# A change to a kernel

A Trainium2 kernel in raw Bass. Each change is traced through the code before it is run; then its result is given, and at the end why.

## The inputs

From the reference program:

~~~python
D_MODEL = 2048
BATCH = 1
SEQ = 256
DEPTH = 1
N_ATTN_HEADS = 8
HEAD_DIM = 128
ATTN_WIDTH = N_ATTN_HEADS * HEAD_DIM
POOL_WIDTH = D_MODEL - ATTN_WIDTH
POOL_WINDOWS = (2, 4, 8, 16)
N_POOL_GROUPS = len(POOL_WINDOWS)
POOL_GROUP_DIM = POOL_WIDTH // N_POOL_GROUPS
MIX_WIDTH = ATTN_WIDTH + POOL_WIDTH
IN_PROJ_WIDTH = 3 * ATTN_WIDTH + POOL_WIDTH
MOBA_BLOCK = 256
MOBA_TOPK = 3
Q_CHUNK = 32
ROT_DIM = HEAD_DIM // 4
ROPE_THETA = 500000.0
D_FF = 5632
EPS = 1e-6
NEG_INF = -1e30
MAX_POS_OFFSET = 1024
kernel_name = "hymba_moba_pool_macaron_layer"
_drawn_inputs = setup_inputs
def setup_inputs(seed: int = 0) -> dict:
    key = jax.random.key(seed)
    ks = jax.random.split(key, 20)
    f32 = jnp.float32
    def normal(k, shape, fan_in):
        return jax.random.normal(k, shape, f32) * (fan_in ** -0.5)
    def gain(k, shape):
        return 1.0 + 0.02 * jax.random.normal(k, shape, f32)
    x = jax.random.normal(ks[0], (BATCH, SEQ, D_MODEL), f32)
    offsets = jax.random.randint(ks[1], (BATCH, 1), 0, MAX_POS_OFFSET, dtype=jnp.int32)
    positions = (jnp.arange(SEQ, dtype=jnp.int32)[None, :] + offsets).astype(jnp.int32)
    return {
        "x": x,
        "positions": positions,
        "norm_ffn1": gain(ks[2], (DEPTH, D_MODEL)),
        "w1_gate": normal(ks[3], (DEPTH, D_MODEL, D_FF), D_MODEL),
        "w1_up": normal(ks[4], (DEPTH, D_MODEL, D_FF), D_MODEL),
        "w1_down": normal(ks[5], (DEPTH, D_FF, D_MODEL), D_FF),
        "norm_mix": gain(ks[6], (DEPTH, D_MODEL)),
        "w_in": normal(ks[7], (DEPTH, D_MODEL, IN_PROJ_WIDTH), D_MODEL),
        "pool_w": normal(ks[8], (DEPTH, N_POOL_GROUPS, POOL_GROUP_DIM, POOL_GROUP_DIM), POOL_GROUP_DIM),
        "pool_scale": 1.0 + 0.1 * jax.random.normal(ks[9], (DEPTH, POOL_WIDTH), f32),
        "w_out": normal(ks[10], (DEPTH, MIX_WIDTH, D_MODEL), MIX_WIDTH),
        "norm_ffn2": gain(ks[11], (DEPTH, D_MODEL)),
        "w2_gate": normal(ks[12], (DEPTH, D_MODEL, D_FF), D_MODEL),
        "w2_up": normal(ks[13], (DEPTH, D_MODEL, D_FF), D_MODEL),
        "w2_down": normal(ks[14], (DEPTH, D_FF, D_MODEL), D_FF),
        "norm_final": gain(ks[15], (D_MODEL,)),
    }
def setup_inputs(seed=0):
    import zlib
    import numpy as np
    out = dict(_drawn_inputs(seed))
    spreads = {}
    factors = {'norm_ffn1': 6.471, 'norm_mix': 5.027, 'norm_ffn2': 8.0, 'norm_final': 2.747}
    for name, (base, spread) in spreads.items():
        noise = np.random.default_rng([zlib.crc32(name.encode()), seed]).standard_normal(out[name].shape)
        drawn = base * np.exp(spread * noise) if base else spread * noise
        out[name] = __import__('jax').numpy.asarray(drawn.astype(out[name].dtype))
    for name, factor in factors.items():
        out[name] = (out[name] * factor).astype(out[name].dtype)
    return out
~~~

## The kernel

This version passes the check below. Parts that the changes do not touch are left out, as marked.

~~~python
from contextlib import ExitStack
import numpy as np
import concourse.bass as bass
from concourse import mybir
F32 = mybir.dt.float32
F32R = mybir.dt.float32r
I32 = mybir.dt.int32
ALU = mybir.AluOpType
ACT = mybir.ActivationFunctionType
AX_X = mybir.AxisListType.X
P = 128
D = 2048
S = 256
FF = 5632
HEADS = 8
HD = 128
AW = HEADS * HD
WINDOWS = (2, 4, 8, 16)
GROUPS = len(WINDOWS)
# ... lines 20 to 24 left out
KT = D // P
FT = FF // P
SB = 4
QCOLS = SB * P
GATE_SBS = FF // QCOLS
PIECE_K = 2
SB_PIECES = KT // PIECE_K
BY_TILE = 2
GROUP_COLS = 2 * P
RAW_SLOTS = 4
SPLIT_SLOTS = 4
TURN = 2 * RAW_SLOTS
# ... lines 37 to 40 left out
GATE_TURNS = 2 * GATE_SBS * SB_PIECES // TURN
FFN_TURNS = GATE_TURNS + ROW_PIECES // TURN
MID_TURNS = 12
MID_TURN = FFN_TURNS
MID_PIECES = MID_TURNS * TURN
U0, W0 = 48, 64
# ... lines 47 to 50 left out
    + tuple((b, kc) for b in (K0, Q1, K1, V1) for kc in range(4))
ROW_ENDS = (14, 16, 24, 32, 40, 48)
QK_BLOCKS, V_BLOCKS = (Q0, K0, Q1, K1), (V0, V1)
U_PIECES = 4
U_GROUPS = (3, 2, 1, 0)
U_BANKS = (6, 0, 6, 0)
# ... lines 57 to 69 stand in the diff
DOWN_BANKS = (0, 2, 0, 2)
FEED_AT, SQUARE_AT, ADD_AT = 6, 7, 3
TURN_H_AT, TURN_STEPS, ROUND_AT, SILU_AT = 4, 8, 12, 12
BLOCK_FEED_AT = 13
LAST_TURN_AT, LAST_FEED_AT = 4, 12
SQ = 32
TAIL_PIECES = 4
SCALED_BY_ACT = (slice(0, QCOLS), slice(QCOLS, 2 * QCOLS))
SCALED_BY_DVE = (slice(2 * QCOLS, 3 * QCOLS), slice(3 * QCOLS, D))
# ... lines 79 to 85 left out
def layer_kernel(nc, x, positions, norm_ffn1, w1_gate, w1_up, w1_down, norm_mix, w_in, pool_w,
                 pool_scale, w_out, norm_ffn2, w2_gate, w2_up, w2_down, norm_final,
                 c_ident, c_mask, c_ratio, c_freq, out):
    with ExitStack() as ctx:
        place = [(nc.sbuf_base + 31) // 32 * 32]
        def at(name, shape, dt, offset=None):
            size = 4
            for n in shape[1:]:
                size *= n
            if offset is None:
                offset = place[0]
                place[0] += (size + 31) // 32 * 32
            return nc.alloc_sbuf_tensor_at(name, shape, dt, offset=offset)
        xr = at("xr", [P, 2, D], F32)
        act_at = place[0]
        act = at("act", [P, KT, 2 * S], F32R)
        h_at = place[0]
# ... lines 103 to 107 left out
        r_row = at("r_row", [P, S], F32)
        ones = at("ones", [P, P], F32)
        ident = at("ident", [P, P], F32)
        gains = at("gains", [P, 3 * KT + 8], F32)
# ... lines 112 to 116 left out
        turned = at("turned", [P, SB, S], F32, h_at + (FT - SB) * 2 * S * 4)
        last_turned = at("last_turned", [P, SB, S], F32, act_at)
        last_block = at("last_block", [P, SB, S], F32, h_at + (FT - SB) * 2 * S * 4)
        x_block = at("x_block", [P, SB, S], F32, act_at + 12 * 2 * S * 4)
        out_rows = at("out_rows", [P, 2, D], F32, act_at)
        out_gain = at("out_gain", [P, D], F32, act_at + 2 * D * 4)
# ... lines 123 to 128 stand in the diff
        window = at("window", [P, 2, 2, S], F32)
        rope_tmp = at("rope_tmp", [P, 2, SB, ROT], F32, pool_at)
        pool_w_sb = at("pool_w_sb", [P, GROUPS, 2, 2 * P], F32)
        mask = at("mask", [P, 3 * P], F32)
        cos = at("cos", [P, 2, ROT], F32)
        sin = at("sin", [P, 2, ROT], F32)
        ratio = at("ratio", [P, GROUPS, 16], F32)
# ... lines 136 to 145 left out
        diag = at("diag", [P, 2, P], F32)
        assert place[0] <= h_at + FT * 2 * S * 4, place[0] - h_at
        place[0] = end
        gain_rows = at("gain_rows", [2 * KT + 8, P], F32, h_at + 16384)
        first_gain_rows = at("first_gain_rows", [KT, P], F32, h_at + 16384 + 4 * P)
        banks = ctx.enter_context(nc.psum_tensor("banks", [P, 8, 512], F32))
        def sem(name):
            return ctx.enter_context(nc.semaphore(name))
        x_landed = [sem(f"x_landed{j}") for j in range(KT // 2)]
# ... lines 155 to 161 left out
        mixconst_landed = sem("mixconst_landed")
        out_gain_landed = sem("out_gain_landed")
        hi_ready = sem("hi_ready")
        lo_ready = sem("lo_ready")
        piece_used = sem("piece_used")
# ... lines 167 to 189 left out
        row_ready = sem("row_ready")
# ... lines 191 to 197 left out
        qk_scaled = sem("qk_scaled")
        rope_step = sem("rope_step")
        qk_ready = sem("qk_ready")
        v_ready = sem("v_ready")
        u_ready = sem("u_ready")
        window_step = sem("window_step")
# ... lines 204 to 209 stand in the diff
        scores_ready = sem("scores_ready")
        scores_masked = sem("scores_masked")
        negmax_ready = sem("negmax_ready")
        exp_ready = sem("exp_ready")
        rowinv_ready = sem("rowinv_ready")
        probs_ready = sem("probs_ready")
# ... lines 216 to 221 left out
        row_scaled_dve = sem("row_scaled_dve")
        out_stored = sem("out_stored")
        ffns = [
            dict(gate=w1_gate, up=w1_up, down=w1_down, turn=0, sb=0, norm=0, added=0),
            dict(gate=w2_gate, up=w2_up, down=w2_down, turn=FFN_TURNS + MID_TURNS, sb=GATE_SBS,
# ... lines 227 to 232 stand in the diff
            def load(dst, src, turn, c, wait=True):
                if wait:
                    sp.wait_ge(lo_ready, turn * TURN + 2 * c - 2 * RAW_SLOTS + 2)
                sp.dma_start(dst, src).then_inc(raw_landed[c % RAW_SLOTS], 16)
            def load_wide(w, kc, col, turn, c, wait=True):
# ... lines 238 to 240 left out
            def load_group(g, half, c):
                load(raw[:, c % RAW_SLOTS, :].rearrange("p (t n) -> p t n", n=GROUP_COLS),
                     w_in[half * 8 * P:(half + 1) * 8 * P,
                          3 * AW + g * GROUP_COLS:3 * AW + (g + 1) * GROUP_COLS]
                     .rearrange("(t p) n -> p t n", p=P), MID_TURN, c)
# ... lines 246 to 249 left out
            def load_gate_up_by_block(f):
                for c, (part, kc) in enumerate(BY_BLOCK):
                    load_wide(f[part], kc, 0, f["turn"], c)
            def load_start():
# ... lines 254 to 271 left out
                for n, g in enumerate((norm_mix, norm_ffn2)):
                    sp.dma_start(gain_rows[n * KT:(n + 1) * KT, :],
                                 g.rearrange("l (k p) -> (l k) p", p=P)).then_inc(const_landed, 16)
                sp.dma_start(gain_rows[2 * KT:2 * KT + 8, :],
# ... lines 276 to 279 left out
            def load_down(f):
                turn = f["turn"] + GATE_TURNS
                for c in range(ROW_PIECES // 2):
                    if f["turn"] and c == 10:
                        sp.wait_ge(piece_used, turn * TURN)
# ... lines 285 to 287 left out
            for f in ffns:
# ... lines 289 to 295 left out
                if f["turn"] == 0:
                    for c in range(4 * MID_TURNS):
                        sb, kc = c // 4, c % 4
                        if c < 24:
                            b, kc = ROW_ORDER[c]
                            load_wide(w_in, kc, ROW_COLS[b], MID_TURN, c)
                        elif c < 32:
                            load_group(U_GROUPS[(c - 24) // 2], c % 2, c)
                        else:
                            load_wide(w_out, W0_ORDER[kc], (sb - 8) * QCOLS, MID_TURN, c)
            for t in range(2):
                for n, cols in enumerate((SCALED_BY_DVE, SCALED_BY_ACT)):
# ... lines 308 to 310 left out
                for n, cols in enumerate((SCALED_BY_DVE, SCALED_BY_ACT)):
# ... lines 312 to 316 left out
        def _(pe):
            def multiply(turn, p, bank, tiles, width, operand):
                s = p % SPLIT_SLOTS
                pe.wait_ge(lo_ready, turn * TURN + p + 1)
                for b in range(width // P):
                    cols = [slice(j * width + b * P, j * width + (b + 1) * P)
                            for j in range(len(tiles))]
                    for j, k in enumerate(tiles):
                        pe.matmul(banks[:, bank + b, :], w_hi[:, s, cols[j]], operand[:, k, :],
                                  start=k == 0, stop=k == KT - 1, skip_group_check=True)
                    for j, k in enumerate(tiles):
                        mm = pe.matmul(banks[:, bank + b, 0:S], w_lo[:, s, cols[j]],
                                       operand[:, k, 0:S], start=False, stop=k == KT - 1,
                                       skip_group_check=True)
                mm.then_inc(piece_used, 1)
            def rows_of(t, s, bank, operand, tiles, first, last):
                dst = banks[:, bank + t, :]
                hi, lo = slice(t * P, (t + 1) * P), slice(S + t * P, S + (t + 1) * P)
                for j, k in enumerate(tiles):
                    w = slice(j * QCOLS, (j + 1) * QCOLS)
                    pe.matmul(dst, operand[:, k, hi], w_hi[:, s, w], start=k == first, stop=False)
                    pe.matmul(dst, operand[:, k, lo], w_hi[:, s, w], start=False, stop=False)
                    mm = pe.matmul(dst, operand[:, k, hi], w_lo[:, s, w], start=False,
                                   stop=k == last)
                return mm
            def multiply_rows(turn, p, bank, operand, tiles, first, last):
                pe.wait_ge(lo_ready, turn * TURN + p + 1)
                for t in range(2):
                    mm = rows_of(t, p % SPLIT_SLOTS, bank, operand, tiles, first, last)
                mm.then_inc(piece_used, 1)
            def early_sums(p, k, operand, part):
                s, w = p % SPLIT_SLOTS, slice(k % PIECE_K * QCOLS, (k % PIECE_K + 1) * QCOLS)
                for t in range(2):
                    half = slice(operand * S + t * P, operand * S + (t + 1) * P)
                    mm = pe.matmul(banks[:, GATE_BANK + t, :], act[:, k, half], part[:, s, w],
                                   start=k == 0 and operand == 0 and part is w_hi,
                                   stop=k == KT - 1 and operand == 1)
                return mm
            def piece_by_tile(p):
# ... lines 356 to 370 left out
                early_sums(p, second, 0, w_lo).then_inc(piece_used, 1)
            def early_piece(p):
# ... lines 373 to 381 left out
                for k in tiles:
                    mm = early_sums(p, k, 1, w_hi)
                mm.then_inc(piece_used, 1)
            def turn_pair(pair):
# ... lines 386 to 388 left out
                for i in range(2):
                    for t in range(2):
                        mm = pe.transpose(banks[:, 4 + pair % 4, i * S + t * P:i * S + (t + 1) * P],
                                          xr[:, t, (2 * pair + i) * P:(2 * pair + i + 1) * P],
                                          ident[:, :])
                mm.then_inc(x_turned, 1)
            def keep_busy(n):
                for _ in range(n):
                    pe.matmul(banks[:, 3, 0:P], ones[:, :], ones[:, :], start=True, stop=True)
            def gate_up(f, i, first):
# ... lines 399 to 405 left out
                for p in range(8):
# ... lines 407 to 414 left out
                    if first:
                        pe.wait_ge(act_ready, f["norm"] * KT + PIECE_K * (p + 1))
                    multiply_rows(turn, p, GATE_BANK, act, (2 * p, 2 * p + 1), 0, KT - 1)
                if not first:
                    pe.wait_ge(product_ready, fi)
                for p in range(8, 16):
                    multiply_rows(turn, p, UP_BANK, act, (2 * p - 16, 2 * p - 15), 0, KT - 1)
                    if fresh and p == 8:
                        pe.wait_ge(const_landed, 16 * 3)
                        pe.transpose(banks[:, 6, 0:2 * KT + 8], gain_rows[:, :],
                                     ident[0:2 * KT + 8, 0:2 * KT + 8]).then_inc(gains_turned, 1)
            def gate_up_by_block(f):
                for c, (part, kc) in enumerate(BY_BLOCK):
                    pe.wait_ge(act_ready, f["norm"] * KT + 4 * (kc + 1))
                    for n in (2 * kc, 2 * kc + 1):
                        multiply_rows(f["turn"], 2 * c + n % 2,
                                      GATE_BANK if part == "gate" else UP_BANK, act,
                                      (2 * n, 2 * n + 1), 0, KT - 1)
            def down(f):
                turn, sb = f["turn"] + GATE_TURNS, f["sb"] + GATE_SBS
                for p in range(ROW_PIECES):
# ... lines 436 to 444 left out
                    if nb == 0:
                        pe.wait_ge(h_ready, f["sb"] + (2 * n + 1) // SB + 1)
                    if f["turn"] == 0 or p < ROW_PIECES - TAIL_PIECES:
                        multiply_rows(turn, p, bank, h, tiles, 0, FT - 1)
                    else:
                        pe.wait_ge(lo_ready, turn * TURN + p + 1)
                        mm = rows_of(0, p % SPLIT_SLOTS, bank, h, tiles, 0, FT - 1)
                if f["turn"]:
                    mm.then_inc(tail_half, 1)
                    for p in range(ROW_PIECES - TAIL_PIECES, ROW_PIECES):
                        n = p % BLOCK_PIECES
                        mm = rows_of(1, p % SPLIT_SLOTS, DOWN_BANKS[3], h, (2 * n, 2 * n + 1), 0,
# ... lines 457 to 464 stand in the diff
                for t, (a, b) in enumerate(KEYS):
                    mm = pe.matmul(banks[:, 4 + hd % 2, a:b], qk[:, hd, t * P:(t + 1) * P],
                                   qk[:, HEADS + hd, 0:b - a], start=True, stop=True)
                mm.then_inc(scores_ready, 1)
            def head_turn(hd):
                pe.wait_ge(probs_ready, hd + 1)
                if hd == 0:
                    pe.wait_ge(qk_scaled, 3)
                else:
                    pe.wait_ge(probsT_ready, hd)
                for j in range(3):
                    mm = pe.transpose(banks[:, 2, j * P:(j + 1) * P],
                                      probs[:, hd % 2, j * P:(j + 1) * P], ident[:, :])
                mm.then_inc(probs_turned, 1)
            def head_values(hd):
                pe.wait_ge(probsT_ready, hd + 1)
# ... lines 481 to 510 stand in the diff
                for p in range(MID_PIECES):
                    if p < U0:
                        b, kc = ROW_ORDER[p // 2]
                        if b in (Q0, V0):
                            pe.wait_ge(act_ready, KT + 4 * (kc + 1))
                        elif b == K1:
                            pe.wait_ge(v_ready, 2)
                        elif b == V1:
# ... lines 519 to 526 stand in the diff
                            pe.wait_ge(qk_scaled, 4)
                        elif n == 0 and j == 1:
                            pe.wait_ge(v_ready, 4)
                        elif n == 0:
                            pe.wait_ge(u_read, j - 1)
                        multiply(MID_TURN, p, U_BANKS[j], range(4 * n, 4 * n + 4), GROUP_COLS, act)
                    else:
                        nb, n = (p - W0) // 8, p % 8
                        if n == 0:
                            if nb == 0:
                                pe.wait_ge(scores_masked, HEADS)
                            elif nb == 1:
                                pe.wait_ge(u_read, 3)
                            else:
                                pe.wait_ge(block_added, W_ADDED + 2 * (nb - 1))
                        k = 4 * W0_ORDER[n // 2] + PIECE_K * (n % 2)
                        if nb == 0:
                            if k < 8:
                                pe.wait_ge(attn_ready, k + 2)
# ... lines 546 to 561 stand in the diff
            pe.transpose(banks[:, 7, 0:KT], first_gain_rows[:, :],
                         ident[0:KT, 0:KT]).then_inc(gains_turned, 1)
            keep_busy(2)
            turn_pair(0)
            keep_busy(2)
            for f in ffns:
# ... lines 568 to 574 left out
        def _(act_e):
            def round_piece(turn, p, n, width, fresh=False):
# ... lines 577 to 579 left out
                elif p % 2 == 0:
                    act_e.wait_ge(raw_landed[(p // 2) % RAW_SLOTS], (turn + p // TURN + 1) * 16)
                if not (fresh and p < SPLIT_SLOTS):
                    act_e.wait_ge(piece_used, turn * TURN + p - SPLIT_SLOTS + 1)
                off = p % 2 * PIECE
                act_e.activation(w_hi[:, s, :], raw[:, (p // 2) % RAW_SLOTS, off:off + PIECE],
                                 ACT.Copy).then_inc(hi_ready, 1)
            def round_tile(p, k):
# ... lines 588 to 592 left out
                act_e.activation(w_hi[:, p, k * QCOLS:(k + 1) * QCOLS], raw[:, 0, off:off + QCOLS],
                                 ACT.Copy).then_inc((tile_hi_ready, hi_ready)[k], 1)
            def feed_tile(norm, k, src):
                act_e.activation(act[:, k, 0:S], src, ACT.Copy,
                                 scale=gains[:, norm * KT + k:norm * KT + k + 1])\
# ... lines 598 to 612 left out
            def scale_rows(s):
                act_e.wait_ge(piece_used, MID_TURN * TURN + ROW_ENDS[QK_BLOCKS[s]])
# ... lines 615 to 619 left out
                for t in range(2):
                    ins = act_e.activation(gu[:, t, :], banks[:, ROW_BANKS[QK_BLOCKS[s]] + t, :], ACT.Copy,
                                           scale=r_col[:, t:t + 1])
                ins.then_inc(qk_scaled, 1)
            def silu(turn, f, first):
                act_e.wait_ge(piece_used, turn * TURN + (14 if first and f["turn"] else TURN))
# ... lines 626 to 628 left out
                for t in range(2):
                    ins = act_e.activation(gu[:, t, :], banks[:, GATE_BANK + t, :], ACT.Silu,
                                           scale=r_col[:, t:t + 1])
                ins.then_inc(silu_ready, 1)
            def round_h(n, k, src):
                act_e.wait_ge(h_turned, n + 1)
                act_e.activation(h[:, bass.ds(k, SB), 0:S],
                                 src[:, :, :], ACT.Copy).then_inc(h_hi_ready, 1)
            def gate_up(f, i, first):
                turn, fi = f["turn"] + 2 * i, f["sb"] + i
                fresh = first and f["turn"] == 0
                for p in range(16):
# ... lines 641 to 645 left out
                    if fresh and p < 8:
                        act_e.wait_ge(x_turned, p + 1)
                        for j in range(2):
                            feed_tile(0, 2 * p + j, banks[:, 4 + p % 4, j * S:(j + 1) * S])
# ... lines 650 to 663 left out
                    if not first and p == ROUND_AT:
                        round_h(fi - 1, SB * i - SB, turned)
# ... lines 666 to 672 left out
            def down(f):
                turn, sb = f["turn"] + GATE_TURNS, f["sb"] + GATE_SBS
                for p in range(ROW_PIECES):
                    nb, n = p // BLOCK_PIECES, p % BLOCK_PIECES
                    round_piece(turn, p, PIECE_K, QCOLS)
                    if p == ROUND_AT:
                        round_h(sb - 1, FT - SB, last_turned)
                    if f["turn"] and p == 19:
                        act_e.wait_ge(ones_ready, 1)
                        act_e.activation(col_tmp[:, 1, :], ones[:, 0:2],
# ... lines 683 to 689 left out
            def last_rows(t):
# ... lines 691 to 702 left out
                for cols in SCALED_BY_ACT:
                    act_e.activation(out_rows[:, t, cols], out_rows[:, t, cols], ACT.Copy,
                                     scale=r_col[:, t:t + 1]).then_inc(row_scaled_act, 1)
            def middle():
                for p in range(MID_PIECES):
                    round_piece(MID_TURN, p, PIECE_K, QCOLS)
                    if p == 4:
                        for dst, src in (
                            (pool_w_sb[:, :, :, :], pool_w.rearrange("g (c p) d -> p g c d", p=P)),
                            (mask[:, 0:P], c_mask[:, 0:P]),
                            (mask[:, P:3 * P], c_mask[:, S:2 * S]),
                            (ratio[:, :, :], c_ratio.rearrange("p (g t) -> p g t", g=GROUPS)),
# ... lines 715 to 718 left out
                        ):
                            act_e.dma_start(dst, src).then_inc(mixconst_landed, 16)
# ... lines 721 to 733 left out
                    if p in (ROW_ENDS[V0] + 3, ROW_ENDS[V1] + 3):
                        vb = 0 if p == ROW_ENDS[V0] + 3 else 1
                        act_e.wait_ge(piece_used, MID_TURN * TURN + ROW_ENDS[V_BLOCKS[vb]])
                        act_e.wait_ge(r_ready, 2)
                        for t in range(2):
                            act_e.activation(v[:, t, vb * QCOLS:(vb + 1) * QCOLS],
                                             banks[:, ROW_BANKS[V_BLOCKS[vb]] + t, :], ACT.Copy,
                                             scale=r_col[:, t:t + 1]).then_inc(v_ready, 1)
                    if p in U_READ_AT:
                        j = U_READ_AT.index(p)
                        g, b = U_GROUPS[j], U_BANKS[j]
                        act_e.wait_ge(piece_used, MID_TURN * TURN + U0 + U_PIECES * (j + 1))
                        act_e.activation(u[:, 2 * g:2 * g + 2, :], banks[:, b:b + 2, S:2 * S],
                                         ACT.Copy).then_inc(half_copied, 1)
                    hd = (p - SCORES_AT - 5) // HEAD_STEP
                    if (p - SCORES_AT - 5) % HEAD_STEP == 0 and 0 <= hd < HEADS:
                        act_e.wait_ge(negmax_ready, hd + 1)
                        for t, (a, b) in enumerate(KEYS):
# ... lines 752 to 755 left out
                    hd = (p - TURN_AT - 4) // HEAD_STEP
                    if (p - TURN_AT - 4) % HEAD_STEP == 0 and 0 <= hd < HEADS:
                        act_e.wait_ge(probs_turned, hd + 1)
                        if hd >= 2:
                            act_e.wait_ge(values_ready, hd - 1)
                        act_e.activation(probsT[:, hd % 2, :], banks[:, 2, 0:3 * P],
                                         ACT.Copy).then_inc(probsT_ready, 1)
                    hd = (p - VALUES_AT - 4) // HEAD_STEP
                    if (p - VALUES_AT - 4) % HEAD_STEP == 0 and 0 <= hd < HEADS:
# ... lines 765 to 778 stand in the diff
                        if p % 8 == SQUARE_AT:
                            feed_block(2, nb - 1)
                            act_e.wait_ge(block_added, W_ADDED + 2 * nb)
                            square_block(2, nb - 1)
            act_e.dma_start(first_gain_rows[:, :], norm_ffn1.rearrange("l (k p) -> (l k) p", p=P))\
# ... lines 784 to 794 left out
        def _(dve):
            def split_piece(turn, p):
                s = p % SPLIT_SLOTS
                dve.wait_ge(hi_ready, turn * TURN + p + 1)
                off = p % 2 * PIECE
                dve.tensor_tensor(w_lo[:, s, :], raw[:, (p // 2) % RAW_SLOTS, off:off + PIECE],
                                  w_hi[:, s, :].bitcast(F32), ALU.subtract).then_inc(lo_ready, 1)
            def split_tile(p, k):
                dve.wait_ge((tile_hi_ready, hi_ready)[k], p + 1)
                w, off = slice(k * QCOLS, (k + 1) * QCOLS), p * PIECE + k * QCOLS
                dve.tensor_tensor(w_lo[:, p, w], raw[:, 0, off:off + QCOLS],
                                  w_hi[:, p, w].bitcast(F32),
                                  ALU.subtract).then_inc((tile_lo_ready, lo_ready)[k], 1)
            def feed_pair(norm, k, srcs):
                dve.wait_ge(act_hi_ready, norm * KT + k + 2)
                for j, src in enumerate(srcs):
                    dve.scalar_tensor_tensor(
                        act[:, k + j, S:2 * S], src, gains[:, norm * KT + k + j:norm * KT + k + j + 1],
                        act[:, k + j, 0:S].bitcast(F32), ALU.mult, ALU.subtract).then_inc(act_ready, 1)
# ... lines 814 to 816 left out
            def turn_squares(dst, src, first, count):
                for m in range(first, first + count):
                    i, j = m // SB, m % SB
                    rows, cols = slice(j * SQ, (j + 1) * SQ), slice(i * SQ, (i + 1) * SQ)
                    ins = dve.transpose(
                        dst[cols, :, :].rearrange("p k (t q) -> p k t q", t=2)[:, :, :, rows],
                        src[rows, :, :].rearrange("p t (k q) -> p k t q", k=SB)[:, :, :, cols])
                return ins
            def turn_block(nb, added, step, steps, dst=x_block):
                dve.wait_ge(block_added, added)
                ins = turn_squares(dst, xr[:, :, nb * QCOLS:(nb + 1) * QCOLS],
# ... lines 828 to 830 left out
            def mean_square(norm):
# ... lines 832 to 835 left out
                dve.tensor_scalar(r_col[:, :], col_tmp[:, 1, :], 1.0 / D, EPS, ALU.mult,
# ... lines 837 to 842 left out
            def inverse_root(n, cols):
# ... lines 844 to 846 left out
                step(dve.tensor_tensor(tmp, y, y, ALU.mult))
                step(dve.scalar_tensor_tensor(tmp, tmp, -0.5, ms, ALU.mult, ALU.mult))
                dve.scalar_tensor_tensor(ms, tmp, 1.5, y, ALU.add, ALU.mult).then_inc(r_ready, 1)
# ... lines 850 to 852 left out
            def product(n, turn):
                dve.wait_ge(piece_used, turn * TURN)
                dve.wait_ge(silu_ready, n + 1)
                for t in range(2):
                    ins = dve.scalar_tensor_tensor(gu[:, t, :], banks[:, UP_BANK + t, :],
                                                   r_col[:, t:t + 1], gu[:, t, :], ALU.mult, ALU.mult)
                ins.then_inc(product_ready, 1)
            def turn_h(n, dst, step):
                dve.wait_ge(product_ready, n + 1)
                ins = turn_squares(dst, gu, 2 * step, 2)
                if step == TURN_STEPS - 1:
                    ins.then_inc(h_turned, 1)
            def split_h(n, k, src):
                dve.wait_ge(h_hi_ready, n + 1)
                dve.tensor_tensor(h[:, bass.ds(k, SB), S:2 * S],
                                  src[:, :, :],
                                  h[:, bass.ds(k, SB), 0:S].bitcast(F32),
                                  ALU.subtract).then_inc(h_ready, 1)
            def add_block(nb, bank, weight, used):
                dve.wait_ge(piece_used, used)
                for t in range(2):
                    row = xr[:, t, nb * QCOLS:(nb + 1) * QCOLS]
                    dve.scalar_tensor_tensor(row, banks[:, bank + t, :], weight, row,
                                             ALU.mult, ALU.add).then_inc(block_added, 1)
            def gate_up(f, i, first):
                turn, fi = f["turn"] + 2 * i, f["sb"] + i
                fresh = first and f["turn"] == 0
                for p in range(16):
# ... lines 881 to 906 left out
                    if fresh and p == 11:
                        dve.wait_ge(gains_turned, 2)
                        dve.tensor_copy(gains[:, KT:3 * KT + 8],
                                        banks[:, 6, 0:2 * KT + 8]).then_inc(gains_ready, 1)
# ... lines 911 to 938 left out
            def gain_block(nb):
# ... lines 940 to 942 left out
                for t in range(2):
                    dve.tensor_tensor(out_rows[:, t, cols], xr[:, t, cols], out_gain[:, cols],
                                      ALU.mult).then_inc(block_gained, 1)
            def last_rows(t):
# ... lines 947 to 949 left out
                dve.scalar_tensor_tensor(row, banks[:, DOWN_BANKS[nb] + t, :], 0.5, row,
                                         ALU.mult, ALU.add).then_inc(block_added, 1)
# ... lines 952 to 954 left out
                dve.tensor_scalar(ms, block_sums[:, t, nb:nb + 1], 1.0 / D, early_mean[:, t:t + 1],
                                  ALU.mult, ALU.add).then_inc(meansq_ready, 1)
                inverse_root(4 + t, slice(t, t + 1))
# ... lines 958 to 960 left out
                dve.tensor_scalar(out_rows[:, t, third], out_rows[:, t, third], ms, None,
                                  ALU.mult).then_inc(row_scaled_dve, 1)
                dve.scalar_tensor_tensor(out_rows[:, t, last], xr[:, t, last], ms, out_gain[:, last],
                                         ALU.mult, ALU.mult).then_inc(row_scaled_dve, 1)
            def angles():
# ... lines 966 to 971 left out
                dve.wait_ge(mixconst_landed, 7 * 16)
                step(dve.tensor_copy(place_of_pos[:, :], pos[:, :]))
                for t in range(2):
                    step(dve.tensor_scalar(trig[:, 0, t, :], freq[:, 0, :], place_of_pos[:, t:t + 1],
                                           None, ALU.mult))
                step(dve.tensor_scalar(turns, ang, 1 / TWO_PI, ROUND_MAGIC, ALU.mult, ALU.add))
                step(dve.tensor_scalar(turns, turns, ROUND_MAGIC, None, ALU.subtract))
                step(dve.scalar_tensor_tensor(red, turns, -PI_A, ang, ALU.mult, ALU.add))
                step(dve.scalar_tensor_tensor(red, turns, -PI_B, red, ALU.mult, ALU.add))
                step(dve.scalar_tensor_tensor(red, turns, -PI_C, red, ALU.mult, ALU.add))
                step(dve.tensor_scalar(red, red, PI_32, -PI_32, ALU.min, ALU.max))
                step(dve.scalar_tensor_tensor(quarter, red, -1.0, red, ALU.mult, ALU.max))
                step(dve.tensor_scalar(quarter, quarter, -1.0, float(np.pi / 2), ALU.mult, ALU.add))
                assert n[0] == TRIG_STEPS
            def rotate(s):
                dve.wait_ge(qk_scaled, s + 1)
                if s == 0:
                    dve.wait_ge(trig_ready, 1)
                rot = gu[:, :, :].rearrange("p t (k q) -> p t k q", k=SB)[:, :, :, 0:ROT]
                half = ROT // 2
                by_head = lambda table, a, b: table[:, :, a:b].unsqueeze(2).to_broadcast(
                    [P, 2, SB, b - a])
                dve.tensor_tensor(rope_tmp[:, :, :, 0:half], rot[:, :, :, half:ROT],
                                  by_head(sin, 0, half), ALU.mult).then_inc(rope_step, 1)
                dve.tensor_tensor(rope_tmp[:, :, :, half:ROT], rot[:, :, :, 0:half],
                                  by_head(sin, half, ROT), ALU.mult).then_inc(rope_step, 1)
                dve.wait_ge(rope_step, 4 * s + 2)
                dve.tensor_tensor(rot, rot, by_head(cos, 0, ROT), ALU.mult).then_inc(rope_step, 1)
                dve.wait_ge(rope_step, 4 * s + 3)
                dve.tensor_tensor(rot, rot, rope_tmp[:, :, :, :], ALU.add).then_inc(rope_step, 1)
            def turn_qk(s, step):
# ... lines 1003 to 1005 left out
                ins = turn_squares(qk[:, k:k + SB, :], gu, first, min(3, 16 - first))
# ... lines 1007 to 1009 left out
            def near_window(g):
# ... lines 1011 to 1014 left out
                dve.wait_ge(u_ready, U_GROUPS.index(g) + 1)
                dve.wait_ge(pooled_hi_groups, 2)
# ... lines 1017 to 1025 left out
                step(dve.tensor_tensor(cur[:, :, 0:16], cur[:, :, 0:16],
                                       ratio[:, g, :].unsqueeze(1).to_broadcast([P, 2, 16]),
                                       ALU.mult))
                dve.scalar_tensor_tensor(own, cur, 1.0 / WINDOWS[g], own, ALU.mult,
                                         ALU.subtract).then_inc(pooled_lo_groups, 1)
            def middle():
                for p in range(MID_PIECES):
                    split_piece(MID_TURN, p)
                    if p == ADD_AT:
                        add_block(3, DOWN_BANKS[3], 0.5, MID_TURN * TURN)
# ... lines 1036 to 1042 left out
                    if p == 11:
                        dve.wait_ge(sines_ready, 2)
                        dve.tensor_tensor(sin[:, :, :], sin[:, :, :],
                                          freq[:, 1:2, :].to_broadcast([P, 2, ROT]),
                                          ALU.mult).then_inc(trig_ready, 1)
                        inverse_root(2, slice(0, 2))
                        for t in range(2):
                            ins = dve.tensor_scalar(diag[:, t, :], ident[:, :], r_col[:, t:t + 1], None,
                                                    ALU.mult)
                        ins.then_inc(diag_ready, 1)
                    for blk, begin in enumerate(ROTATE_AT):
                        if p == begin:
                            rotate(blk)
                        elif begin < p < begin + 7:
# ... lines 1057 to 1063 stand in the diff
                        us = u[:, 2 * g:2 * g + 2, :]
                        dve.wait_ge(half_copied, 1 + j)
                        dve.tensor_tensor(us, banks[:, b:b + 2, 0:S], us, ALU.add)\
                           .then_inc(u_read, 1)
                        dve.wait_ge(u_read, 1 + j)
                        dve.wait_ge(row_ready, 1)
                        dve.tensor_tensor(us, us, across(r_row[:, :], 2),
                                          ALU.mult).then_inc(u_ready, 1)
                    if p in NEAR_AT:
                        near_window(NEAR_AT[p])
                    hd = (p - SCORES_AT - 4) // HEAD_STEP
                    if (p - SCORES_AT - 4) % HEAD_STEP == 0 and 0 <= hd < HEADS:
                        if hd >= 2:
                            dve.wait_ge(probs_turned, hd - 1)
                        dve.wait_ge(scores_ready, hd + 1)
                        dve.scalar_tensor_tensor(
                            probs[:, hd % 2, 0:3 * P], banks[:, 4 + hd % 2, 0:3 * P], SCALE,
                            mask[:, 0:3 * P], ALU.mult, ALU.add).then_inc(scores_masked, 1)
                        dve.wait_ge(scores_masked, hd + 1)
                        for t, (a, b) in enumerate(KEYS):
# ... lines 1084 to 1087 left out
                    hd = (p - SCORES_AT - 5) // HEAD_STEP
                    if (p - SCORES_AT - 5) % HEAD_STEP == 0 and 0 <= hd < HEADS:
# ... lines 1090 to 1093 left out
                        for t, (a, b) in enumerate(KEYS):
                            row = probs[:, hd % 2, a:b]
                            ins = dve.tensor_scalar(row, row, rowinv[:, hd % 2, t:t + 1], None,
                                                    ALU.mult)
                        ins.then_inc(probs_ready, 1)
                    hd = (p - VALUES_AT - 5) // HEAD_STEP
                    if (p - VALUES_AT - 5) % HEAD_STEP == 0 and 0 <= hd < HEADS:
                        dve.wait_ge(attn_hi_ready, hd + 1)
# ... lines 1102 to 1117 stand in the diff
                        if p % 8 == ADD_AT:
                            add_block(nb - 1, W_BANKS[nb - 1], 1.0, MID_TURN * TURN + W0 + 8 * nb)
                        if 0 <= p % 8 - ADD_AT < 4:
                            turn_block(nb - 1, W_ADDED + 2 * nb, p % 8 - ADD_AT, 4)
                        if p % 8 == SQUARE_AT:
                            feed_block(2, nb - 1)
            dve.memset(ones[:, :], 1.0).then_inc(ones_ready, 1)
            dve.wait_ge(gains_turned, 1)
            dve.tensor_copy(gains[:, 0:KT], banks[:, 7, 0:KT]).then_inc(gains_ready, 1)
# ... lines 1127 to 1136 left out
        def _(pool):
            def far_windows():
# ... lines 1139 to 1143 left out
                for g in (3, 2):
                    pool.wait_ge(u_ready, U_GROUPS.index(g) + 1)
# ... lines 1146 to 1154 left out
                    step(pool.tensor_tensor(cur[:, :, 0:16], cur[:, :, 0:16],
                                            ratio[:, g, :].unsqueeze(1).to_broadcast([P, 2, 16]),
                                            ALU.mult))
                    step(pool.tensor_scalar(cur, cur, 1.0 / WINDOWS[g], None, ALU.mult))
                    pool.tensor_tensor(own, cur, own, ALU.subtract).then_inc(pooled_hi_groups, 1)
# ... lines 1160 to 1162 left out
QK_TILES = (0, HEADS, SB, HEADS + SB)
# ... lines 1164 to 1167 left out
def shape_constants():
# ... lines 1169 to 1176 left out
    return {
        "c_ident": np.eye(P, dtype=f),
        "c_mask": mask.astype(f),
        "c_ratio": np.broadcast_to(ratio.astype(f), (P, 16 * GROUPS)).copy(),
# ... lines 1181 to 1202 left out
~~~

## The check

Each version is built for the chip and then run in the instruction-level simulator with its race detector on. The run must end, and the outputs must be finite and agree with the reference within bounds. A version can fail by a data race, a semaphore race, a deadlock, NaN or inf, wrong values, a read of memory that it has not written, or a refusal by the build. The simulator fills memory that was never written with NaN and refuses most reads of bytes that still belong to an earlier tile. The race detector takes semaphore waits and drains, with what follows from them, as order. Queue order serves between TensorE's matmuls and transposes, except in the row-tile case below; on another engine it does not order a compute instruction's write after an earlier compute instruction's read, whatever the distance. It also counts as data races, when nothing orders them, two engines on one PSUM bank and 32-partition quadrant, reads included; two matmuls from different row tiles of one tiling mode into one bank and quadrant; and two Pool instructions in which different Q7 cores both read or both write the same 16 partitions, the cores being counted from each operand's start partition. A wait on an engine's compute instruction covers its earlier compute instructions. Most reads of SBUF or PSUM bytes last written under another tensor's name are refused, padding included.

## Change 1, to the kernel above

~~~diff
--- before.py
+++ after.py
@@ -57,13 +57,16 @@
 U_READ_AT = tuple(U0 + U_PIECES * (j + 1) + 3 for j in range(GROUPS))
 NEAR_AT = {65: 1, 67: 0}
 ROTATE_AT = (18, 28, 36, 44)
-SPREAD_AT, ROW_AT = 19, 24
+ROW_AT = 40
 W_BANKS = (4, 6, 4, 6)
 W0_ORDER = (0, 1, 3, 2)
 HEAD_STEP = 3
-SCORES_AT, TURN_AT, VALUES_AT = 36, 39, 43
+SCORES_AT, TURN_AT, VALUES_AT = 36, 39, 42
 KEYS = ((0, P), (P, 3 * P))
-POOL_HI_AT, POOL_LO_AT = 67, 68
+MIX_AT, MIXED_AT = 67, 71
+MIX_GROUPS, MIX_BANKS = (3, 2, 1, 0), (0, 6, 2, 0)
+MIX_WEIGHTS_AT = (60, 61)
+POOLED_AT = {67: (3, 2), 69: (1, 0)}
 GATE_BANK, UP_BANK = 0, 2
 BY_BLOCK = tuple((part, kc) for blocks in ((0, 1, 2), (3,)) for part in ("gate", "up")
                  for kc in blocks)
@@ -123,6 +126,9 @@
         end = place[0]
         place[0] = h_at + KT * 2 * S * 4
         qk = at("qk", [P, 2 * HEADS, S], F32)
+        mix_hi = at("mix_hi", [P, GROUPS, 2, 2 * P], F32R, h_at + KT * 2 * S * 4)
+        mix_lo = at("mix_lo", [P, GROUPS, 2, 2 * P], F32R, h_at + (KT + SB) * 2 * S * 4)
+        pooled = at("pooled", [P, 2 * GROUPS, 2 * S], F32R, act_at + SB * 2 * S * 4)
         v = at("v", [P, 2, AW], F32)
         u = at("u", [P, 2 * GROUPS, S], F32)
         pool_at = place[0]
@@ -204,6 +210,10 @@
         pool_step = sem("pool_step")
         pooled_hi_groups = sem("pooled_hi_groups")
         pooled_lo_groups = sem("pooled_lo_groups")
+        mix_hi_ready = sem("mix_hi_ready")
+        mix_lo_ready = sem("mix_lo_ready")
+        pooled_hi_ready = sem("pooled_hi_ready")
+        pooled_lo_ready = sem("pooled_lo_ready")
         pool_mixed = sem("pool_mixed")
         pool_mix_hi = sem("pool_mix_hi")
         pool_mix_ready = sem("pool_mix_ready")
@@ -227,6 +237,8 @@
                  norm=2, added=4 * ROW_BLOCKS),
         ]
         W_ADDED = 2 * ROW_BLOCKS
+        def mixed_sums(g, db):
+            return banks[:, MIX_BANKS[g] + db, 0:S]
         block = ctx.enter_context(nc.Block())
         @block.sync
         def _(sp):
@@ -457,8 +469,6 @@
                                      FT - 1)
                     mm.then_inc(tail_half, 1)
             def head_scores(hd):
-                if hd == 0:
-                    pe.wait_ge(row_ready, 1)
                 pe.wait_ge(qk_ready, 2 if hd < 4 else 4)
                 if hd >= 2:
                     pe.wait_ge(scores_masked, hd - 1)
@@ -481,30 +491,38 @@
                 pe.wait_ge(v_ready, 2 if hd < 4 else 4)
                 if hd >= 1:
                     pe.wait_ge(attn_ready, hd)
+                else:
+                    pe.wait_ge(row_ready, 1)
                 d = slice(hd * HD, (hd + 1) * HD)
                 pe.matmul(banks[:, 3, 0:S], v[:, 0, d], probsT[:, hd % 2, 0:S],
                           start=True, stop=False, skip_group_check=True)
                 pe.matmul(banks[:, 3, P:S], v[:, 1, d], probsT[:, hd % 2, S:S + P],
                           start=False, stop=True, skip_group_check=True).then_inc(values_ready, 1)
-            def mix_groups(gs, done):
-                pe.wait_ge(done, 2)
+            def mix_groups():
+                pe.wait_ge(mix_lo_ready, 2)
                 pe.wait_ge(u_read, 4)
                 pe.wait_ge(attn_ready, HEADS)
-                if gs[0] == 0:
-                    pe.wait_ge(pool_mix_ready, 4)
-                for g in gs:
+                for j, g in enumerate(MIX_GROUPS):
+                    pe.wait_ge(pooled_lo_ready, j + 1)
                     for db in range(2):
+                        if g == MIX_GROUPS[3]:
+                            pe.wait_ge(pool_mix_ready, db + 1)
+                        dst, d = mixed_sums(g, db), slice(db * P, (db + 1) * P)
                         for c in range(2):
-                            mm = pe.matmul(banks[:, 2 * (g % 2) + db, 0:S],
-                                           pool_w_sb[:, g, c, db * P:(db + 1) * P],
-                                           u[:, 2 * g + c, :], start=c == 0, stop=c == 1)
+                            k = 2 * g + c
+                            pe.matmul(dst, mix_hi[:, g, c, d], pooled[:, k, 0:S], start=c == 0,
+                                      stop=False)
+                            pe.matmul(dst, mix_hi[:, g, c, d], pooled[:, k, S:2 * S], start=False,
+                                      stop=False)
+                            mm = pe.matmul(dst, mix_lo[:, g, c, d], pooled[:, k, 0:S], start=False,
+                                           stop=c == 1)
                         mm.then_inc(pool_mixed, 1)
             def spread_r():
                 pe.wait_ge(diag_ready, 1)
                 pe.wait_ge(ones_ready, 1)
-                pe.wait_ge(qk_scaled, 1)
+                pe.wait_ge(qk_scaled, 3)
                 for t in range(2):
-                    mm = pe.matmul(banks[:, 4, t * P:(t + 1) * P], ones[:, :], diag[:, t, :],
+                    mm = pe.matmul(banks[:, 3, t * P:(t + 1) * P], ones[:, :], diag[:, t, :],
                                    start=True, stop=True)
                 mm.then_inc(row_turned, 1)
             def middle():
@@ -519,8 +537,6 @@
                             pe.wait_ge(qk_scaled, 2)
                         k = 4 * kc + PIECE_K * (p % 2)
                         multiply_rows(MID_TURN, p, ROW_BANKS[b], act, (k, k + 1), 0, KT - 1)
-                        if p == SPREAD_AT:
-                            spread_r()
                     elif p < W0:
                         j, n = (p - U0) // U_PIECES, p % U_PIECES
                         if n == 0 and j == 0:
@@ -546,16 +562,16 @@
                             else:
                                 pe.wait_ge(pool_mix_ready, (k - 12 if k >= 12 else k - 4) + 2)
                         multiply_rows(MID_TURN, p, W_BANKS[nb], h, (k, k + 1), 0, 11)
+                    if (p - VALUES_AT) % HEAD_STEP == 0 and 0 <= (p - VALUES_AT) // HEAD_STEP < HEADS:
+                        head_values((p - VALUES_AT) // HEAD_STEP)
+                    if (p - TURN_AT) % HEAD_STEP == 0 and 0 <= (p - TURN_AT) // HEAD_STEP < HEADS:
+                        head_turn((p - TURN_AT) // HEAD_STEP)
+                    if p == SCORES_AT:
+                        spread_r()
                     if (p - SCORES_AT) % HEAD_STEP == 0 and 0 <= (p - SCORES_AT) // HEAD_STEP < HEADS:
                         head_scores((p - SCORES_AT) // HEAD_STEP)
-                    if (p - TURN_AT) % HEAD_STEP == 0 and 0 <= (p - TURN_AT) // HEAD_STEP < HEADS:
-                        head_turn((p - TURN_AT) // HEAD_STEP)
-                    if (p - VALUES_AT) % HEAD_STEP == 0 and 0 <= (p - VALUES_AT) // HEAD_STEP < HEADS:
-                        head_values((p - VALUES_AT) // HEAD_STEP)
-                    if p == POOL_HI_AT:
-                        mix_groups((2, 3), pooled_hi_groups)
-                    if p == POOL_LO_AT:
-                        mix_groups((0, 1), pooled_lo_groups)
+                    if p == MIX_AT:
+                        mix_groups()
             pe.wait_ge(ones_ready, 1)
             keep_busy(4)
             pe.wait_ge(first_const_landed, 16 * 2)
@@ -765,14 +781,29 @@
                         act_e.wait_ge(values_ready, hd + 1)
                         act_e.activation(h[:, hd, 0:S], banks[:, 3, 0:S],
                                          ACT.Copy).then_inc(attn_hi_ready, 1)
-                    if p in (POOL_HI_AT + 4, POOL_LO_AT + 4):
-                        gs = (2, 3) if p == POOL_HI_AT + 4 else (0, 1)
-                        for j, g in enumerate(gs):
+                    if p in MIX_WEIGHTS_AT:
+                        gs = slice(2 * MIX_WEIGHTS_AT.index(p), 2 * MIX_WEIGHTS_AT.index(p) + 2)
+                        act_e.wait_ge(mixconst_landed, 7 * 16)
+                        act_e.wait_ge(scores_ready, HEADS)
+                        act_e.activation(mix_hi[:, gs, :, :], pool_w_sb[:, gs, :, :],
+                                         ACT.Copy).then_inc(mix_hi_ready, 1)
+                    if p in POOLED_AT:
+                        act_e.wait_ge(piece_used, MID_TURN * TURN + W0)
+                        for g in POOLED_AT[p]:
+                            if g >= 2:
+                                act_e.wait_ge(pooled_hi_groups, 4 - g)
+                            else:
+                                act_e.wait_ge(pooled_lo_groups, 2 - g)
+                            act_e.activation(pooled[:, 2 * g:2 * g + 2, 0:S],
+                                             u[:, 2 * g:2 * g + 2, :],
+                                             ACT.Copy).then_inc(pooled_hi_ready, 1)
+                    if p == MIXED_AT:
+                        for j, g in enumerate(MIX_GROUPS):
                             for db in range(2):
-                                act_e.wait_ge(pool_mixed, (4 if gs[0] == 0 else 0) + 2 * j + db + 1)
-                                act_e.activation(h[:, HEADS + 2 * g + db, 0:S],
-                                                 banks[:, 2 * (g % 2) + db, 0:S], ACT.Copy,
-                                                 scale=gains[:, 3 * KT + 2 * g + db:3 * KT + 2 * g + db + 1])\
+                                k = 2 * g + db
+                                act_e.wait_ge(pool_mixed, 2 * j + db + 1)
+                                act_e.activation(h[:, HEADS + k, 0:S], mixed_sums(g, db), ACT.Copy,
+                                                 scale=gains[:, 3 * KT + k:3 * KT + k + 1])\
                                      .then_inc(pool_mix_hi, 1)
                     if p >= W0 + 8:
                         nb = (p - W0) // 8
@@ -1057,7 +1088,7 @@
                             turn_qk(blk, p - begin - 1)
                     if p == ROW_AT:
                         dve.wait_ge(row_turned, 1)
-                        dve.tensor_copy(r_row[:, :], banks[:, 4, 0:S]).then_inc(row_ready, 1)
+                        dve.tensor_copy(r_row[:, :], banks[:, 3, 0:S]).then_inc(row_ready, 1)
                     if p in U_READ_AT:
                         j = U_READ_AT.index(p)
                         g, b = U_GROUPS[j], U_BANKS[j]
@@ -1102,16 +1133,29 @@
                         dve.tensor_tensor(h[:, hd, S:2 * S], banks[:, 3, 0:S],
                                           h[:, hd, 0:S].bitcast(F32),
                                           ALU.subtract).then_inc(attn_ready, 1)
-                    if p in (POOL_HI_AT + 4, POOL_LO_AT + 4):
-                        gs = (2, 3) if p == POOL_HI_AT + 4 else (0, 1)
-                        for j, g in enumerate(gs):
+                    if p in MIX_WEIGHTS_AT:
+                        n = MIX_WEIGHTS_AT.index(p)
+                        gs = slice(2 * n, 2 * n + 2)
+                        dve.wait_ge(mix_hi_ready, n + 1)
+                        dve.tensor_tensor(mix_lo[:, gs, :, :], pool_w_sb[:, gs, :, :],
+                                          mix_hi[:, gs, :, :].bitcast(F32),
+                                          ALU.subtract).then_inc(mix_lo_ready, 1)
+                    if p in POOLED_AT:
+                        for j, g in enumerate(POOLED_AT[p]):
+                            dve.wait_ge(pooled_hi_ready, (1 if g >= 2 else 3) + j)
+                            dve.tensor_tensor(pooled[:, 2 * g:2 * g + 2, S:2 * S],
+                                              u[:, 2 * g:2 * g + 2, :],
+                                              pooled[:, 2 * g:2 * g + 2, 0:S].bitcast(F32),
+                                              ALU.subtract).then_inc(pooled_lo_ready, 1)
+                    if p == MIXED_AT:
+                        for j, g in enumerate(MIX_GROUPS):
                             for db in range(2):
-                                k = HEADS + 2 * g + db
-                                dve.wait_ge(pool_mix_hi, (4 if gs[0] == 0 else 0) + 2 * j + db + 1)
+                                k = 2 * g + db
+                                dve.wait_ge(pool_mix_hi, 2 * j + db + 1)
                                 dve.scalar_tensor_tensor(
-                                    h[:, k, S:2 * S], banks[:, 2 * (g % 2) + db, 0:S],
-                                    gains[:, 3 * KT + 2 * g + db:3 * KT + 2 * g + db + 1],
-                                    h[:, k, 0:S].bitcast(F32), ALU.mult,
+                                    h[:, HEADS + k, S:2 * S], mixed_sums(g, db),
+                                    gains[:, 3 * KT + k:3 * KT + k + 1],
+                                    h[:, HEADS + k, 0:S].bitcast(F32), ALU.mult,
                                     ALU.subtract).then_inc(pool_mix_ready, 1)
                     if p >= W0 + 8:
                         nb = (p - W0) // 8
~~~

### Trace

1. The hunks in order.
- Constants: `ROW_AT = 40` replaces `SPREAD_AT, ROW_AT = 19, 24`; `VALUES_AT` goes 43 to 42; `MIX_AT = 67`, `MIXED_AT = 71`, `MIX_GROUPS = (3, 2, 1, 0)`, `MIX_BANKS = (0, 6, 2, 0)`, `MIX_WEIGHTS_AT`, `POOLED_AT` are new.
- SBUF: `mix_hi`, `mix_lo` overlay `qk`; `pooled` overlays `act` tiles 4 to 11.
- Four semaphores: `mix_hi_ready`, `mix_lo_ready`, `pooled_hi_ready`, `pooled_lo_ready`; helper `mixed_sums`.
- `head_scores` loses `row_ready`; `head_values(0)` gains it; `mix_groups` becomes hi/lo matmuls over all groups; `spread_r` moves from bank 4 to bank 3 and waits `qk_scaled` 3.
- PE `middle`: `spread_r` moves to p = 36, and the per-step order becomes values, turn, scores; one mix call remains.
- ACT and DVE: weight split at 60, 61; pooled split at 67, 69; scaled pool output at 71. `r_row` is copied from bank 3.

2. Does `spread_r` in bank 3 collide? `head_turn(0)` already waits `qk_scaled` 3 for bank 2, which is consistent with Q1 in banks 2 and 3; `ROW_BANKS` itself is left out. The third `qk_scaled` increment follows both of ACT's reads. DVE reads bank 3 after `row_turned` 1, and the first `head_values` write waits `row_ready` 1. Bank 4 no longer holds r, so the wait dropped from `head_scores(0)` has nothing left to guard.

3. Can the new PE order deadlock? ACT's `round_piece(p)` needs `piece_used` p − 3, so a PE blocked after piece p lets ACT and DVE reach step p + 4.
- p = 36: PE waits for Q1's scaling. DVE issues `split_piece` 36 before `rotate(2)`, and ACT may go to step 40. The call site of `scale_rows` is left out.
- - p = 39: `turn(0)` needs `probs_ready` 1 from DVE step 41, which needs scores 0.
- p = 42: `values(0)` needs `probsT_ready` 1 from ACT step 43; `turn(1)` needs DVE step 44, fed by scores 1 from p = 39.
- p = 48: scores 4 needs `qk_ready` 4, around DVE step 50, within reach.
- p = 63: `values(7)` needs `attn_ready` 7 at DVE step 65.
No cycle appears in the printed waits.

4. Mix weights. `mix_hi` is 4·2·256·4 = 8192 bytes, covering `qk` tiles 0 to 7; `mix_lo` starts 4·2048 = 8192 bytes later, covering tiles 8 to 15. ACT waits `scores_ready` 8, the last reader of `qk`, and `mixconst_landed` 7·16. DVE's `mix_lo` follows `mix_hi_ready`, so it follows both waits. PE's `mix_lo_ready` 2 covers all four groups.

5. `pooled` lies at `act` tiles 4 to 11 (16384 bytes). ACT waits `piece_used` of `W0`, meaning pieces 0 to 63 are done, the last reads of `act` by the U pieces. `pooled_hi_ready` counts 1 to 4 in group order 3, 2, 1, 0, and DVE waits 1, 2, 3, 4 in that order. PE waits `pooled_lo_ready` j + 1 for the same order. The Pool side raises `pooled_hi_groups` for 3 then 2, matching `4 - g`; DVE's near windows run 1 then 0, matching `2 - g`. These counts agree.

6. Mix banks. Group 3 uses banks 0, 1; group 2 banks 2, 3; group 1 banks 6, 7; group 0 banks 0, 1 again. Before the mix, `u_read` 4 releases 0 and 6, and `attn_ready` 8 releases 2 and 3. Group 0 waits `pool_mix_ready` db + 1, which is group 3's own evacuation of that bank. PE has used 68 pieces then, and ACT `round_piece(71)` needs exactly 68, so step 71 is reachable and the wait is satisfiable.

7. Who consumes the mixed output, and in which order does it arrive? DVE at step 71 runs `for j, g in enumerate(MIX_GROUPS)` and increments `pool_mix_ready` per tile:
- counts 1, 2: g = 3, `h` tiles 14, 15;
- counts 3, 4: g = 2, tiles 12, 13;
- counts 5, 6: g = 1, tiles 10, 11;
- counts 7, 8: g = 0, tiles 8, 9.
The consumer is unchanged: `k = 4 * W0_ORDER[n // 2] + PIECE_K * (n % 2)` with `W0_ORDER = (0, 1, 3, 2)`, and `pe.wait_ge(pool_mix_ready, (k - 12 if k >= 12 else k - 4) + 2)`.
- p = 68: k = 12, waits 2, reads tiles 12, 13, which need 4.
- p = 69: k = 14, waits 4, reads 14, 15: satisfied.
- p = 70: k = 8, waits 6, reads 8, 9, which need 8.
- p = 71: k = 10, waits 8: satisfied.
The removed code produced (2, 3) first and then (0, 1), in line with these counts.

8. Does another wait order piece 68 after group 2's writes? PE's preceding work is `mix_groups`, whose strongest wait on this semaphore is 2. `multiply_rows` adds `lo_ready` for piece 68, raised by DVE at step 68, before step 71. `pool_mixed` is raised by PE itself. So PE may read `h[:, 12, ...]` through `rows_of` while ACT's `h[:, HEADS + k, 0:S]` write and DVE's `h[:, HEADS + k, S:2 * S]` write for group 2 are unordered with it. Engines run independently unless a semaphore joins them, as the Trainium skill's architecture overview states. Nothing closes this.

9. Would the stale read be refused instead? Tiles 12 and 13 were last written under the name `h` in the first FFN, so they hold finite old values. An undetected run would add a wrong product, but the unordered access comes first.

10. Remaining place: W block 1 starts in bank 6 at p = 72 with only `u_read` 3 waited. Piece 71 already waited `pool_mix_ready` 8, so group 1's readers of banks 6 and 7 are finished.

11. Weighing: steps 2 to 6 and 10 show no fault in the printed lines. Step 7's mismatch between production order 3, 2, 1, 0 and a wait built for 2, 3, 0, 1 leaves pieces 68 and 70 reading `h` tiles that ACT and DVE have no order with. It does not depend on a rare schedule. The forecast is a data race on `h`, with wrong values as its consequence.

Verdict before the run: it fails with a data race (chance of passing: 4 in 100).

### Result

The version failed with a data race.

~~~text
RaceCondition: Single-core race (core 0)
READ(h_51) without proper synchronization with prior op WRITE(h_51) which is Activation instruction #488, but this READ is only synchronized with Activation instructions through #487.
Prior Instruction I-6228 : ACT Activation wait:S[pool_mixed]>=3 out=[dt.float32r@h_51_set+6144:[[22528, 128], [1, 256]]] in=[dt.float32@banks_set+1024:[[4096, 128], [1, 256]], 0, dt.float32@gains_59_set+52:[[56, 128], [1, 1]], 0] func=ActivationFunctionType.Copy  update:S[pool_mix_hi]++1
Current Instruction I-3435 :  PE Matmult wait:S[lo_ready]>=333 out=[dt.float32@banks_set+2048:[[4096, 128], [1, 512]]] in=[dt.float32r@w_hi_53_set:[[4096, 128], [1, 512]], dt.float32r@h_51_set+6144:[[22528, 128], [1, 128]]] start_tensor_calc=False stop_tensor_calc=False tile_size=(128, 128) tile_position=(0, 0) 
~~~

## Trying a fix

Step 7 found it. Offset 6144 of `h` is tile 12; ACT's write after `pool_mixed` 3 is group 2's first, and `lo_ready` 333 marks piece 68. The counts for tiles 12, 14, 8, 10 must be 4, 2, 8, 6, hence `16 - k`, which keeps `MIX_GROUPS`.

~~~diff
--- before.py
+++ after.py
@@ -561,5 +561,5 @@
                                 pe.wait_ge(attn_ready, k + 2)
                             else:
-                                pe.wait_ge(pool_mix_ready, (k - 12 if k >= 12 else k - 4) + 2)
+                                pe.wait_ge(pool_mix_ready, 16 - k)
                         multiply_rows(MID_TURN, p, W_BANKS[nb], h, (k, k + 1), 0, 11)
                     if (p - VALUES_AT) % HEAD_STEP == 0 and 0 <= (p - VALUES_AT) // HEAD_STEP < HEADS:
~~~

Each piece from 68 to 71 now waits for both tiles it reads: piece 68 for DVE's fourth increment, piece 70 for the eighth. All eight come at step 71, which needs only pieces through 67 and the mix at p = 67, so no cycle arises. The increments come in order from DVE. Banks 6 and 7 are free before piece 72. What remains is a fault in left-out lines that this race hid, such as an overlay or a bank. Chance of passing: 88 in 100.

The patched version passed the check.

The pass confirms that `16 - k` gives pieces 68 to 71 the counts 4, 2, 8 and 6 that their tiles need; the patched version was not run on a chip. It cures the fault and keeps every hunk of the change. No wait exceeds what its tiles need; piece 68 gives up only the start that the race allowed. No other printed line waits by the old order, and piece 70's share was not run alone.

## Why change 1 failed

The deciding rule, that a counting wait covers only the increments issued up to its count, follows from the code and the message. Before the change, groups (2, 3) and then (0, 1) came in the order for which the counts were written, and that protected these reads. The Trainium skill's architecture overview makes engines independent except through semaphores, so a chip could multiply stale tiles: harm.

The trace in hindsight. Steps 7 and 8 decided it: production counts set against consumer waits, then the search for any other wait. Both hold. Step 2 rests on `ROW_BANKS`, whose values are left out, and step 3 partly on the unprinted calls of `scale_rows` and lines of `turn_qk`. The passing run shows no fault in the moved `spread_r`, the new PE order, the mix banks or the overlays of `mix_hi`, `mix_lo` and `pooled`, all of which the patched version keeps. Step 9's stale-value outcome was not run. Step 10 raised no fault; in the patched version the wait for `pool_mix_ready` 8 comes at piece 70, still before piece 72.

To carry over. When a change reorders the loop that increments a counting semaphore, tabulate which tile each count now stands for and compare it with every unchanged consumer's wait and the tiles that consumer reads.
